# A change to a kernel

A Trainium2 kernel in raw Bass. Each change is traced through the code before it is run; then its result is given, and at the end why.

## The inputs

From the reference program:

~~~python
D_MODEL = 1024
BATCH = 1
SEQ = 256
DEPTH = 2
N_HEADS = 16
HEAD_DIM = D_MODEL // N_HEADS
D_FF = ((8 * D_MODEL // 3 + 127) // 128) * 128
CONV_WIDTH = 3
CHUNK = 64
Q_BLOCK = 128
N_A_LAYERS = DEPTH // 2
N_B_LAYERS = DEPTH - N_A_LAYERS
RMS_EPS = 1e-6
FORGET_BIAS = 3.0
N_MIXERS = 2
N_ATTN_LAYERS = (DEPTH + 1) // 2
N_REC_LAYERS = DEPTH // 2
HEAD_DIM_2 = 64
N_HEADS_2 = D_MODEL // HEAD_DIM_2
N_KV_HEADS = 2
GROUP = N_HEADS_2 // N_KV_HEADS
ATTN_WIDTH = N_HEADS_2 * HEAD_DIM_2
KV_WIDTH = N_KV_HEADS * HEAD_DIM_2
ATTN_IN = 2 * ATTN_WIDTH + 2 * KV_WIDTH
WINDOW = 128
ATTN_BLOCK = 128
ROPE_THETA = 500000.0
ROPE_DIM = HEAD_DIM_2 // 4
REC_HEADS = 8
REC_KEY_DIM = 128
REC_VALUE_DIM = D_MODEL // REC_HEADS
FORGET_DIM = REC_HEADS * REC_KEY_DIM
REC_WIDTH = REC_HEADS * REC_VALUE_DIM
REC_IN = 2 * FORGET_DIM + 2 * REC_WIDTH
REC_CHUNK = 32
NORM_EPS = 1e-6
_drawn_inputs = setup_inputs
def setup_inputs(seed=0):
    out = dict(first_inputs(seed))
    for name, value in second_inputs(seed + 1).items():
        if name != "x":
            out[name + "_2"] = value
    return out
def setup_inputs(seed=0):
    import zlib
    import numpy as np
    out = dict(_drawn_inputs(seed))
    spreads = {}
    factors = {'pre_norm_w_2': 3.141,
     'post_norm_w_2': 4.831,
     'attn_sinks_2': 5.254,
     'rec_lb_logits_2': 2.802,
     'rec_gnorm_w_2': 27.207,
     'attn_b_out_2': 8.0}
    for name, (base, spread) in spreads.items():
        noise = np.random.default_rng([zlib.crc32(name.encode()), seed]).standard_normal(out[name].shape)
        drawn = base * np.exp(spread * noise) if base else spread * noise
        out[name] = __import__('jax').numpy.asarray(drawn.astype(out[name].dtype))
    for name, factor in factors.items():
        out[name] = (out[name] * factor).astype(out[name].dtype)
    return out
~~~

## The kernel

This version passes the check below. Parts that the changes do not touch are left out, as marked.

~~~python
from contextlib import ExitStack
import numpy as np
import concourse.bass as bass
from concourse import mybir
F32 = mybir.dt.float32
F32R = mybir.dt.float32r
BF16 = mybir.dt.bfloat16
I32 = mybir.dt.int32
I8 = mybir.dt.int8
ALU = mybir.AluOpType
ACT = mybir.ActivationFunctionType
AX = mybir.AxisListType
P = 128
D = 1024
T = 256
TT = T // P
KT = D // P
H = 16
F2 = 48
DH = D // H
FF = 2816
NJ = FF // 256
# ... lines 23 to 31 left out
HL = 3
# ... lines 33 to 61 left out
def build(nc, stream, pvec, post_g, x_in, wf, bf, b_in, b_out, sinks, gnorm, pos, out):
    with ExitStack() as ctx:
        def sb(name, shape, dt=F32):
            return ctx.enter_context(nc.sbuf_tensor(name, shape, dt))
        def sem(name):
            return ctx.enter_context(nc.semaphore(name))
# ... lines 68 to 75 left out
        hn = sb("hn", [P, TT, D])
# ... lines 77 to 79 left out
        gbc = sb("gbc", [P, D])
# ... lines 81 to 86 left out
        neg_tri_r = sb("neg_tri_r", [P, P], F32R)
# ... lines 88 to 104 left out
        st = sb("st", [P, 12, 9, TT])
# ... lines 106 to 113 left out
        psD = ctx.enter_context(nc.psum_tensor("psD", [P, 4, 512], F32))
# ... lines 115 to 121 left out
        unit_done = sem("unit_done")
# ... lines 123 to 136 left out
        consts_dve = sem("consts_dve")
        act_step = sem("act_step")
        dve_step = sem("dve_step")
        pool_step = sem("pool_step")
        norm_ss = sem("norm_ss")
        norm_half = sem("norm_half")
        pre_mean = sem("pre_mean")
        norm_mean = sem("norm_mean")
        norm_scale = sem("norm_scale")
        row_scale = sem("row_scale")
# ... lines 147 to 151 left out
        rows_done = sem("rows_done")
# ... lines 153 to 155 left out
        h_new = sem("h_new")
# ... lines 157 to 208 left out
        gT_hi = oT_hi[:, 0:4, :].rearrange("p (b a) t -> p b a t", b=2)
        gT_lo = oT_lo[:, 0:4, :].rearrange("p (b a) t -> p b a t", b=2)
# ... lines 211 to 237 left out
        def o_bank(i, tt, c):
            if i in (0, 2, 4):
                return psC[:, 2 * tt + 1 - c, :]
            return psD[:, 2 * tt + c, :]
        def xpart(n, b):
            if n % 2:
                return psD[:, b, :]
            return psC[:, 2 * ((E_FIRST[n] + 1) % 2) + b, :] if b < 2 else psD[:, b - 2, :]
# ... lines 246 to 258 left out
        def _(sp):
            for tt in range(TT):
                sp.dma_start(h[:, tt, :], x_in[0, tt * P:tt * P + P, :]).then_inc(x_loaded[tt], 16)
            for u in range(EARLY):
                for q in range(4):
                    cols = slice(512 * q, 512 * q + 512)
                    sp.dma_start(raw[:, u, cols], stream[u, :, cols]).then_inc(quarter_loaded[4 * u + q], 16)
# ... lines 266 to 276 left out
            for tt in range(TT):
                for c in range(2):
                    sp.wait_ge(h_new, 2 * TT * 5 + 2 * tt + c + 1)
# ... lines 280 to 282 left out
        def _(pool):
# ... lines 284 to 301 left out
            nc.gpsimd.tensor_tensor(st[:, 0, 4, :], st[:, 0, 3, :], minus_half[:, :], ALU.pow).then_inc(row_scale, TT)
# ... lines 303 to 335 left out
            pool.dma_start(gbc[:, :], post_g[0].partition_broadcast(P)).then_inc(gbc_loaded, 16)
            def next_gain(i):
                pool.wait_ge(h_new, 2 * TT * i)
                pool.dma_start(gbc[:, :], post_g[i].partition_broadcast(P)).then_inc(gbc_loaded, 16)
# ... lines 340 to 344 left out
            def pre_scales(i):
                pool.wait_ge(pre_mean, i + 1)
                nc.gpsimd.tensor_tensor(st[:, 2 * i, 4, :], st[:, 2 * i, 3, :], minus_half[:, :], ALU.pow).then_inc(row_scale, TT)
# ... lines 348 to 362 left out
        def _(act):
# ... lines 364 to 369 left out
            def split_hi(u, slot, raw_slot, loads, peeled):
                act.wait_ge(raw_loaded[raw_slot], 16 * loads)
                if not peeled or u >= HL:
                    act.wait_ge(unit_done, u - HL + 1)
                nc.scalar.activation(w_hi[:, slot, :], raw[:, raw_slot, :], ACT.Copy).then_inc(hi_done, 1)
            def split_to(n):
                for u in range(nsplit[0], min(n, NU)):
                    split_hi(u, u % HL, u % RAW, whole_loads(u), True)
                nsplit[0] = max(nsplit[0], min(n, NU))
            def split_quarter(u, q):
                cols = slice(512 * q, 512 * q + 512)
                if q == 0:
                    assert u == nsplit[0]
                    act.wait_ge(raw_loaded[u % RAW], 16 * whole_loads(u))
                    act.wait_ge(unit_done, u - HL + 1)
                ins = nc.scalar.activation(w_hi[:, u % HL, cols], raw[:, u % RAW, cols], ACT.Copy)
# ... lines 386 to 388 left out
            def early_quarter(u, q):
                cols = slice(512 * q, 512 * q + 512)
# ... lines 391 to 394 left out
                nc.scalar.activation(w_hi[:, u, cols], raw[:, u, cols], ACT.Copy).then_inc(hi_done if q == 3 else quarter_hi, 1)
                nsplit[0] = u + 1
            def mean_square(n, tt, c, src, junk):
                nc.scalar.activation(junk, src, ACT.Square, scale=D ** -0.5,
                                     accum_out=st[:, n, c, tt:tt + 1]).then_inc(norm_ss, 1)
            def junk(tt, c):
# ... lines 401 to 406 stand in the diff
                        ins = nc.scalar.activation((oT_hi if n == 2 else xT_hi)[:, k, :], src[:, (k % 2) * T:(k % 2) * T + T], ACT.Copy,
                                                   scale=col(gain, k))
# ... lines 409 to 422 stand in the diff
                    ins = nc.scalar.activation(xT_hi[:, k, :], xpart(2, b)[:, (k % 2) * T:(k % 2) * T + T], ACT.Copy, scale=col("kv", k))
                ins.then_inc(kv_hi_done, 1)
            def post(i):
                for tt, c in post_steps(i):
                    act.wait_ge(*rows_wait(i, tt, c))
                    mean_square(2 * i + 1, tt, c, o_bank(i, tt, c), junk(tt, c))
            def chunk_wait(name, c):
                act.wait_ge(unit_done, U0[name] + 2 * c + 2)
            def evac(name, c, dst, n):
                chunk_wait(name, c)
                act.wait_ge(row_scale, TT * n + 2)
                nc.scalar.activation(dst, bank(E0[name] + c, 1), ACT.Copy, scale=st[:, 2 * n, 4, 1:2]).then_inc(chunk_freed_s, 1)
            def conv_ffn(layer):
# ... lines 436 to 440 left out
                def centre(j, par):
                    for g in range(2):
                        act.wait_ge(f["scaled"], 2 * j + g + 1)
                        for a in range(2):
                            at = PV["conv"] + layer * 176 + (2 * j + a) * 8 + g * 4
                            ins = nc.scalar.activation(cv[:, par, g, a, :], xs[:, g, a, :], ACT.Identity,
                                                       scale=pv[:, bass.ds(at + 2, 1)], bias=pv[:, bass.ds(at + 3, 1)])
                        ins.then_inc(f["centre"], 1)
                def gelu(j, par):
                    act.wait_ge(f["gate"], j + 1)
                    nc.scalar.activation(ge[:, par, :], cv[:, par, 0, :, :].rearrange("p a t -> p (a t)"),
                                         ACT.Gelu_apprx_tanh).then_inc(f["gelu"], 1)
                def gate_hi(j, par, peeled):
                    act.wait_ge(f["g"], j + 1)
                    if not peeled or j >= 2:
                        act.wait_ge(unit_done, u0 + 3 * j - 1 + (2 if peeled and j == NJ - 1 else 0))
                    nc.scalar.activation(gT_hi[:, par].rearrange("p a t -> p (a t)"), gf, ACT.Copy).then_inc(f["g_hi"], 1)
# ... lines 458 to 471 left out
                with act.Fori(0, (NJ - 5) // 2) as i:
                    for par in range(2):
                        j = 2 * i + (3 + par)
                        def split(k):
                            first = u0 + 3 * (3 + par) + k
# ... lines 477 to 486 left out
            def stick():
# ... lines 488 to 505 left out
                def values_evac(g):
                    e = E0["sb_qkv"] + 3 * g + 2
                    act.wait_ge(unit_done, u0 + 3 * g + 3)
                    act.wait_ge(row_scale, TT)
                    for tt in range(TT):
                        ins = nc.scalar.activation(vt[:, tt, 256 * g:256 * g + 256], bank(e, 0)[:, 256 * tt:256 * tt + 256], ACT.Copy,
                                                   scale=st[:, 0, 4, tt:tt + 1])
# ... lines 513 to 546 left out
            def fox():
# ... lines 548 to 552 left out
                def values_evac(g):
                    e = E0["fox_kv"] + 2 * g + 1
                    act.wait_ge(unit_done, u0 + 2 * g + 2)
                    act.wait_ge(row_scale, TT * 2 + 2)
                    for tt in range(TT):
                        ins = nc.scalar.activation(vt[:, tt, 256 * g:256 * g + 256], bank(e, 0)[:, 256 * tt:256 * tt + 256], ACT.Copy,
                                                   scale=st[:, 4, 4, tt:tt + 1])
# ... lines 560 to 571 left out
            def window():
                s = sm[1]
                u0 = U0["at_z"]
                def gate_tanh(i):
# ... lines 576 to 578 left out
                    for a in range(2):
                        nc.scalar.activation(gate_th[:, a, :], zT[:, 2 * i + a, :], ACT.Tanh, bias=half_bz[:, 2 * i + a:2 * i + a + 1],
                                             scale=0.5)
# ... lines 582 to 608 left out
            pre_squares(0, 0)
            pre(0, "sb_pre")
            pre_squares(0, 1)
# ... lines 612 to 614 left out
            nc.scalar.activation(neg_tri_r[:, :], neg_tri[:, :], ACT.Copy).then_inc(consts_act, 1)
            act.wait_ge(ones_made, 1)
            nc.scalar.activation(neg_ones_r[:, :], neg_ones[:, :], ACT.Copy).then_inc(consts_act, 1)
            split_to(5)
            stick()
# ... lines 620 to 626 stand in the diff
            split_to(U0["fox_q"] + 1)
# ... lines 628 to 634 stand in the diff
            keys_x(1)
            split_to(U0["fox_q"] + 3)
# ... lines 637 to 639 left out
            act.wait_ge(unit_done, U0["fox_q"] + 4)
# ... lines 641 to 646 left out
            settle(nc.scalar.activation(ftmp[:, 1, :], ftmp[:, 1, :], ACT.Exp, scale=-1.0))
            nc.scalar.activation(ftmp[:, 1, :], ftmp[:, 1, :], ACT.Ln, bias=1.0).then_inc(forget["ln"], 1)
            split_to(U0["fox_kv"] + 4)
            fox()
# ... lines 651 to 657 stand in the diff
            split_to(U0["at_kv"] + 1)
# ... lines 659 to 665 stand in the diff
            nc.scalar.activation(bout_hi, bout_row, ACT.Copy, scale=-1.0).then_inc(bias_split, 1)
            split_to(U0["at_z"] + 3)
            window()
# ... lines 669 to 675 stand in the diff
            act.wait_ge(rec["bound"], 1)
            nc.scalar.activation(lbv[:, 1, :], lbv[:, 0, :], ACT.Sigmoid)
            nc.scalar.activation(lbv[:, 2, :], lbv[:, 0, :], ACT.Sigmoid, scale=-1.0).then_inc(rec["bounds"], 1)
            def sigmoids(c):
# ... lines 680 to 682 left out
                nc.scalar.activation(kk[:, half], LV[:, half], ACT.Sigmoid, scale=-1.0).then_inc(rec["sigmoid"], 1)
# ... lines 684 to 687 left out
            def gate_silu(c):
                act.wait_ge(chunk_freed_v, V_FREED[E0["rec_z"] + c])
                act.wait_ge(chunk_freed_s, S_FREED[E0["rec_z"] + c])
                part = hn[:, :, 512 * c:512 * c + 512]
# ... lines 692 to 705 left out
            evac("rec_z", 0, hn[:, 1, 0:512], 5)
# ... lines 707 to 713 left out
            def out_squares(tt):
                act.wait_ge(rec["o"], tt + 1)
                for b in range(2):
                    at = tt * D + 512 * b
                    nc.scalar.activation(X[0][:, at:at + 512], psD[:, 2 * tt + b, :], ACT.Square).then_inc(rec["osq"], 1)
            def out_guess(tt):
# ... lines 720 to 722 left out
                nc.scalar.activation(rst[:, 2, r], rst[:, 1, r], ACT.Exp, scale=-0.5).then_inc(rec["oguess"], 1)
# ... lines 724 to 738 left out
        def _(dve):
# ... lines 740 to 752 left out
            def split_to(n):
                for u in range(nsplit[0], min(n, NU)):
                    split_lo(u, u % HL, u % RAW)
                nsplit[0] = max(nsplit[0], min(n, NU))
            def split_quarter(u, q):
                cols = slice(512 * q, 512 * q + 512)
# ... lines 759 to 761 left out
                ins = V.tensor_tensor(w_lo[:, u % HL, cols], raw[:, u % RAW, cols], w_hi[:, u % HL, cols].bitcast(F32), ALU.subtract)
# ... lines 763 to 765 left out
            def early_quarter(u, q):
                cols = slice(512 * q, 512 * q + 512)
# ... lines 768 to 771 left out
                V.tensor_tensor(w_lo[:, u, cols], raw[:, u, cols], w_hi[:, u, cols].bitcast(F32),
                                ALU.subtract).then_inc(lo_done if q == 3 else quarter_lo, 1)
                nsplit[0] = u + 1
            def half_mean(n, tt):
                at = slice(tt, tt + 1)
                dve.wait_ge(norm_ss, squares(n, tt, 0))
                V.tensor_scalar(st[:, n, 2, at], st[:, n, 0, at], EPS, None, ALU.add).then_inc(norm_half, 1)
            def row_mean(n, tt):
                at = slice(tt, tt + 1)
                dve.wait_ge(norm_ss, squares(n, tt, 1))
                dve.wait_ge(norm_half, TT * (n // 2) + tt + 1)
# ... lines 783 to 788 stand in the diff
                        ins = V.scalar_tensor_tensor(lo[:, k, :], xpart(n, b)[:, (k % 2) * T:(k % 2) * T + T], col(gain, k),
                                                     hi[:, k, :].bitcast(F32), ALU.mult, ALU.subtract)
# ... lines 791 to 793 left out
            def pre_means(n):
                stats = st[:, 2 * n]
                dve.wait_ge(norm_ss, squares(2 * n, 1, 1))
                V.scalar_tensor_tensor(stats[:, 3, :], stats[:, 0, :], EPS, stats[:, 1, :], ALU.add, ALU.add).then_inc(pre_mean, 1)
            def pre_diagonals(n):
# ... lines 799 to 801 left out
                for tt in range(TT):
                    V.tensor_scalar(scale_diag[:, tt * P:tt * P + P], ident[:, :], st[:, 2 * n, 4, tt:tt + 1], None,
# ... lines 804 to 807 left out
            def post(i):
                n = 2 * i + 1
                dve.wait_ge(gbc_loaded, 16 * (i + 1))
                def gain(tt, c):
# ... lines 812 to 839 stand in the diff
                dve.wait_ge(unit_done, U0[name] + 2 * c + 2)
            def evac(name, c, dst, n):
                chunk_wait(name, c)
                V.tensor_scalar(dst, bank(E0[name] + c, 0), st[:, 2 * n, 4, 0:1], None, ALU.mult).then_inc(chunk_freed_v, 1)
# ... lines 844 to 846 left out
            def evac_features(name, c, dst, scale=None, signal=None, first=0):
                chunk_wait(name, c)
                for b in range(2):
                    k = 4 * (c - first) + 2 * b
                    src, out_ = along(bank(E0[name] + c, b)), dst[:, k:k + 2, :]
                    if scale is None:
                        ins = V.tensor_tensor(out_, src, row_bc, ALU.mult)
                    else:
                        ins = V.scalar_tensor_tensor(out_, src, scale, row_bc, ALU.mult, ALU.mult)
# ... lines 856 to 858 left out
                if signal is not None:
                    dve.wait_ge(chunk_freed_v, V_FREED[E0[name] + c])
                    V.memset(st[:, 0, 3, :], 0.0).then_inc(signal, 1)
            def conv_ffn(layer):
                f, u0, e0 = ffn[layer], U0[f"ffn{layer}"], E0[f"ffn{layer}"]
                def scaled(j, e, up_done):
                    dve.wait_ge(unit_done, up_done)
                    for g in range(2):
                        V.tensor_tensor(xs[:, g], along(psC[:, 2 * (e % 2) + g, :]), row_bc, ALU.mult).then_inc(f["scaled"], 1)
                def taps(j, par):
# ... lines 869 to 884 left out
                def gate_lo(j, par):
                    dve.wait_ge(f["g_hi"], j + 1)
                    V.tensor_tensor(gT_lo[:, par].rearrange("p a t -> p (a t)"), gf,
                                    gT_hi[:, par].rearrange("p a t -> p (a t)").bitcast(F32), ALU.subtract).then_inc(f["g_lo"], 1)
# ... lines 889 to 903 left out
                with dve.Fori(0, (NJ - 5) // 2) as i:
                    for par in range(2):
                        j = 2 * i + (3 + par)
                        def split(k):
                            first = u0 + 3 * (3 + par) + k
# ... lines 909 to 919 left out
            def stick():
                s = sz
                e0, u0 = E0["sb_qkv"], U0["sb_qkv"]
                def queries(g):
                    dve.wait_ge(unit_done, u0 + 3 * g + 1)
                    V.scalar_tensor_tensor(qT[:, 2 * g:2 * g + 2, :], along(bank(e0 + 3 * g, 0)), QSCALE, row_bc, ALU.mult,
                                           ALU.mult).then_inc(chunk_freed_v, 1)
                def keys(g):
                    dve.wait_ge(unit_done, u0 + 3 * g + 2)
                    V.tensor_tensor(kT[:, 2 * g:2 * g + 2, :], along(bank(e0 + 3 * g + 1, 0)), row_bc, ALU.mult).then_inc(chunk_freed_v, 1)
                def keep(p):
# ... lines 931 to 935 left out
                    if p == 6:
                        dve.wait_ge(unit_done, u0 + 12)
# ... lines 938 to 986 left out
            def fox_keys(g):
                dve.wait_ge(unit_done, U0["fox_kv"] + 2 * g + 1)
# ... lines 989 to 1017 left out
            def keys_and_values():
                e = E0["at_kv"]
                dve.wait_ge(unit_done, U0["at_kv"] + 1)
# ... lines 1021 to 1050 left out
            def window():
                s = sm[1]
                u0 = U0["at_z"]
                def gate_rows(i):
                    dve.wait_ge(unit_done, u0 + i + 1)
                    V.tensor_tensor(zT[:, 2 * i:2 * i + 2, :], along(bank(E0["at_z"] + i, 0)), row_bc, ALU.mult).then_inc(gate["z"], 1)
                    dve.wait_ge(gate["z"], i + 1)
                    V.memset(st[:, 0, 3, :], 0.0).then_inc(chunk_freed_v, 1)
# ... lines 1059 to 1112 left out
                out_lo(5)
                pair_max(1, 7)
                split_to(u0 + 8)
# ... lines 1116 to 1121 stand in the diff
                dve.wait_ge(pos_loaded, 16)
                settle(V.tensor_copy(pos_f[:, :], pos_i[:, :]))
                inv_freq = np.float32(ROPE_THETA) ** (-(np.arange(ROPE_HALF, dtype=np.float32) * np.float32(2.0) / np.float32(2 * ROPE_HALF)))
# ... lines 1125 to 1147 left out
            pre_means(0)
            pre_diagonals(0)
            split_to(3)
            pre_spread(0)
            stick()
# ... lines 1153 to 1159 stand in the diff
            pre_spread(1)
# ... lines 1161 to 1167 stand in the diff
            keys_x(0)
            keys_x(1)
# ... lines 1170 to 1190 left out
            V.tensor_copy(neg_f_all[0:F2, 0:P], neg_f[0:F2, 0:P].bitcast(F32)).then_inc(forget["cum"], 1)
            fox_keys(0)
# ... lines 1193 to 1199 stand in the diff
            pre_spread(3)
# ... lines 1201 to 1207 stand in the diff
            pre_spread(4)
            dve.wait_ge(bias_loaded, 32)
# ... lines 1210 to 1218 left out
            copy_turned(0)
            split_to(U0["at_z"] + 1)
# ... lines 1221 to 1227 stand in the diff
            split_to(U0["rec_f"] + 3)
            pre_spread(5)
# ... lines 1230 to 1259 left out
            tiles = sc_diag.rearrange("p (g t) -> p g t", t=P)
# ... lines 1261 to 1317 left out
            def gain_gate(c):
                dve.wait_ge(rec["silu"], c + 3)
                part = hn[:, :, 512 * c:512 * c + 512].rearrange("p t (h v) -> p t h v", v=P)
                gain = gn_bc[:, :].unsqueeze(1).unsqueeze(1).to_broadcast([P, TT, 4, P])
                V.tensor_tensor(part, part, gain, ALU.mult).then_inc(rec["gate"], 1)
# ... lines 1323 to 1332 left out
            def out_gate(tt):
# ... lines 1334 to 1345 left out
                og = X[1][:, tt * D:tt * D + D].rearrange("p (h v) -> p h v", v=P)
# ... lines 1347 to 1365 left out
        def _(pe):
            MM = nc.tensor.matmul
            def product3(out, lhs, rhs, start, stop):
                MM(out, lhs[0], rhs[0], start=start, stop=False, skip_group_check=True)
                MM(out, lhs[0], rhs[1], start=False, stop=False, skip_group_check=True)
                return MM(out, lhs[1], rhs[0], start=False, stop=stop, skip_group_check=True)
            def stay_warm(out, count, constant):
                for _ in range(count):
                    MM(out, constant[:, :], constant[:, :], start=True, stop=True, skip_group_check=True)
            def turn(n):
                if n == 0:
# ... lines 1377 to 1383 stand in the diff
                        if n and k % 4 == 0:
                            pe.wait_ge(h_new, 2 * (TT * (n - 1) + tt) + k // 4 + 1)
                        at = (k % 2) * T + tt * P
                        nc.tensor.transpose(xpart(n, k // 2)[:, at:at + P], h[:, tt, k * P:k * P + P], ident[:, :]).then_inc(xT_turned, 1)
                if n % 2:
                    stay_warm(bank(E_FIRST[n], 0)[:, 0:P], 3, neg_tri_r)
                elif n:
                    stay_warm(psD[:, 3, 0:P], 3, neg_tri_r)
                else:
                    stay_warm(psD[:, 3, 0:P], 2, ident)
# ... lines 1394 to 1406 left out
            def features_half(u, uslot, e, half, xt):
                hi = w_hi[:, uslot, :].rearrange("p (k n) -> p k n", k=4)
                lo = w_lo[:, uslot, :].rearrange("p (k n) -> p k n", k=4)
# ... lines 1410 to 1417 left out
                ins.then_inc(unit_done, 1)
            def features_first(u0, e, xt, n):
                for half in range(2):
                    u = u0 + half
                    hi, lo = (a(u).rearrange("p (k n) -> p k n", k=4) for a in (unit_hi, unit_lo))
# ... lines 1423 to 1441 left out
                    ins.then_inc(unit_done, 1)
# ... lines 1443 to 1454 left out
            def token_rows(u, out, half, tt, xt):
                hi = unit_hi(u).rearrange("p (k n) -> p k n", k=4)
                lo = unit_lo(u).rearrange("p (k n) -> p k n", k=4)
# ... lines 1458 to 1462 left out
            def tokens_half(u, outs, half, xt):
# ... lines 1464 to 1466 left out
                ins.then_inc(unit_done, 1)
            def narrow_first(u, e, xt, n):
                hi, lo = (a(u).rearrange("p (k n) -> p k n", k=KT) for a in (unit_hi, unit_lo))
                pe.wait_ge(lo_done, u + 1)
                for tt in range(TT):
                    out, rows = bank(e, tt)[:, 0:256], slice(tt * P, tt * P + P)
                    for b in range(4):
# ... lines 1474 to 1482 left out
                        for k in (2 * b, 2 * b + 1):
                            ins = MM(out, xt[1][:, k, rows], hi[:, k, :], start=False, stop=(k == KT - 1), skip_group_check=True)
                ins.then_inc(unit_done, 1)
# ... lines 1486 to 1491 left out
            def quartered(u, e, xt):
                hi, lo = (a(u).rearrange("p (k n) -> p k n", k=KT) for a in (unit_hi, unit_lo))
                outs_ = [bank(e, 0)[:, a * T:a * T + T] for a in range(2)]
                for b in range(4):
# ... lines 1496 to 1503 left out
                    for k in (2 * b, 2 * b + 1):
                        for a, out in enumerate(outs_):
                            MM(out, hi[:, k, a * P:a * P + P], xt[0][:, k, :], start=(k == 0 and a == 0), stop=False, skip_group_check=True)
                            MM(out, lo[:, k, a * P:a * P + P], xt[0][:, k, :], start=False, stop=False, skip_group_check=True)
                    if u == 0:
                        x_lo_wait(0, b)
                    for k in (2 * b, 2 * b + 1):
                        for a, out in enumerate(outs_):
                            ins = MM(out, hi[:, k, a * P:a * P + P], xt[1][:, k, :], start=False, stop=(k == KT - 1), skip_group_check=True)
                ins.then_inc(unit_done, 1)
            def conv_ffn(layer):
# ... lines 1515 to 1534 stand in the diff
                    if j >= 2:
                        pe.wait_ge(f["scaled"], 2 * (j - 1))
                    else:
                        wait_banks(e)
                    if j == 0:
                        features_first(u, e, xt, pre_n)
                        return
# ... lines 1542 to 1548 stand in the diff
                    down_peeled(j - 1, u0 + 3 * j + 1)
                with pe.Fori(0, (NJ - 5) // 2) as i:
                    for par in range(2):
                        j0 = 3 + par
                        first = u0 + 3 * j0 - 1
# ... lines 1554 to 1565 stand in the diff
                    wait_banks(e)
                    pe.wait_ge(lo_done, u + 1)
                hi, lo = (w(u).rearrange("p (k n) -> p k n", k=KT) for w in (unit_hi, unit_lo))
                out = bank(e, 0)[:, a * T:a * T + T]
                for k in range(4 * half, 4 * half + 4):
                    ins = product3(out, (hi[:, k, a * P:a * P + P], lo[:, k, a * P:a * P + P]), (xT_hi[:, k, :], xT_lo[:, k, :]),
                                   start=(k == 0 and a == 0), stop=(k == KT - 1))
                if part == 3:
                    ins.then_inc(unit_done, 1)
            def tokens_piece(e, u, part):
# ... lines 1576 to 1579 left out
                hi, lo = (w(u).rearrange("p (k n) -> p k n", k=KT) for w in (unit_hi, unit_lo))
                out = bank(e, 0)[:, 256 * tt:256 * tt + 256]
                rows = slice(tt * P, tt * P + P)
                for k in range(4 * half, 4 * half + 4):
                    ins = product3(out, (xT_hi[:, k, rows], xT_lo[:, k, rows]), (hi[:, k, :], lo[:, k, :]),
                                   start=(k == 0 and tt == 0), stop=(k == KT - 1))
                if part == 3:
                    ins.then_inc(unit_done, 1)
            def out_piece(i, u0, c, tt, tiles, first):
                u = u0 + (2 if tiles[0] >= 4 else 0) + c
                pe.wait_ge(lo_done, u + 1)
                hi, lo = (w(u).rearrange("p (k n) -> p k n", k=4) for w in (unit_hi, unit_lo))
                rows = slice(tt * P, tt * P + P)
                for k in tiles:
# ... lines 1594 to 1599 stand in the diff
                for r in range(2):
                    for b in range(3):
                        cols = slice(P * b, P * b + P)
                        ins = nc.tensor.transpose(psD[:, 2 * (p % 2) + r, cols], pair_p[p % 3][:, r, cols], ident[:, :])
                ins.then_inc(s["turned"], 1)
            def outs(w, p):
# ... lines 1606 to 1610 left out
                first = [(p // 4 if w else 2 * p + r) * DH for r in range(2)]
                for r in range(2):
                    MM(o[r], vt[:, 0, first[r]:first[r] + DH], pair_pT[w][p % 2][:, r, 0:T], start=True, stop=False, skip_group_check=True)
                for r in range(2):
                    ins = MM(o[r][:, P:T], vt[:, 1, first[r]:first[r] + DH], pair_pT[w][p % 2][:, r, T:384], start=False, stop=True,
# ... lines 1616 to 1623 left out
            def stick():
# ... lines 1625 to 1649 left out
                def outs_(p):
# ... lines 1651 to 1654 left out
                    first = [(2 * p + r) * DH for r in range(2)]
# ... lines 1656 to 1663 left out
                def piece(c, tt, tiles):
                    return out_piece(0, uo, c, tt, tiles, True)
# ... lines 1666 to 1691 left out
                piece(0, 1, (2, 3)).then_inc(unit_done, 1)
# ... lines 1693 to 1697 left out
                piece(1, 0, (2, 3))
                steps(55)
# ... lines 1700 to 1717 stand in the diff
                e0, u0, uo = E0["fox_kv"], U0["fox_kv"], U0["fox_o"]
                def keys(g, part):
# ... lines 1720 to 1735 left out
                def piece(c, tt, tiles):
                    return out_piece(2, uo, c, tt, tiles, True)
# ... lines 1738 to 1784 left out
                turn_probs(0, 6)
                out_ready(4)
                piece(0, 0, (2, 3))
                piece(0, 1, (2, 3)).then_inc(unit_done, 1)
# ... lines 1789 to 1793 left out
                turn_probs(0, 7)
                piece(1, 0, (2, 3))
                piece(1, 1, (2, 3)).then_inc(unit_done, 1)
# ... lines 1797 to 1812 stand in the diff
                def gate_piece(i, part):
                    features_piece(E0["at_z"] + i, uz + i, part)
                def bias_rows(c):
                    pe.wait_ge(bias_split, 2)
                    for tt in range(TT):
                        for part, first in ((bout_hi, True), (bout_lo, False)):
                            MM(o_bank(4, tt, c), neg_ones_r[0:1, :], part[:, 512 * c:512 * c + 512], start=first, stop=False,
                               skip_group_check=True)
                def piece(c, tt, tiles):
                    return out_piece(4, uo, c, tt, tiles, False)
# ... lines 1823 to 1860 left out
                turn_probs(1, 2)
# ... lines 1862 to 1866 left out
                turn_probs(1, 3)
# ... lines 1868 to 1875 left out
                turn_probs(1, 4)
# ... lines 1877 to 1884 left out
                turn_probs(1, 5)
                piece(0, 1, (2, 3)).then_inc(unit_done, 1)
                piece(1, 0, (2, 3))
                outs(1, 5)
                piece(1, 1, (2, 3)).then_inc(unit_done, 1)
                logits(7)
# ... lines 1891 to 1911 stand in the diff
            stick()
            turn(1)
# ... lines 1914 to 1986 left out
            for name, c in (("rec_i", 0), ("rec_i", 1), ("rec_z", 0), ("rec_z", 1)):
                e = E0[name] + c
                wait_banks(e)
                for half in range(2):
                    u = U0[name] + 2 * c + half
                    pe.wait_ge(lo_done, u + 1)
                    for tt in range(TT):
                        ins = token_rows(u, bank(e, tt), half, tt, xt)
                        if tt:
                            ins.then_inc(unit_done, 1)
# ... lines 1997 to 2012 left out
            for u, half, tt in ((0, 0, 0), (1, 1, 0), (2, 0, 0), (0, 0, 1), (1, 1, 1), (2, 0, 1), (3, 1, 0), (3, 1, 1)):
# ... lines 2014 to 2016 left out
                if tt:
                    ins.then_inc(unit_done, 1)
                elif u == 3:
                    ins.then_inc(rows_done, 1)
# ... lines 2021 to 2034 left out
def ffn_units(up, down):
    cols = np.stack([up[:, :FF].reshape(D, NJ, 256), up[:, FF:].reshape(D, NJ, 256)], axis=2)
# ... lines 2037 to 2081 left out
~~~

## The check

Each version is built for the chip and then run in the instruction-level simulator with its race detector on. The run must end, and the outputs must be finite and agree with the reference within bounds. A version can fail by a data race, a semaphore race, a deadlock, NaN or inf, wrong values, a read of memory that it has not written, or a refusal by the build. The simulator fills memory that was never written with NaN and refuses most reads of bytes that still belong to an earlier tile.

## Change 1, to the kernel above

~~~diff
--- before.py
+++ after.py
@@ -401,6 +401,8 @@
                 return kT[:, 4 * tt:4 * tt + 4, :].rearrange("p k t -> p (k t)")[:, 512 * c:512 * c + 512]
             def pre(n, gain):
                 for b in range(4):
+                    if n and b == 1:
+                        pre_square(n, 1, 1)
                     act.wait_ge(xT_turned, KT * TT * n + KT + 2 * b + 2)
                     src = xpart(n, b)
                     for k in (2 * b, 2 * b + 1):
@@ -409,14 +411,16 @@
                     ins.then_inc(xT_hi_done, 1)
                     if n == 0:
                         early_quarter(0, b)
-            def pre_squares(n, tt):
+            def pre_square(n, tt, c):
                 if n == 0:
                     act.wait_ge(x_loaded[tt], 16)
+                else:
+                    act.wait_ge(h_new, 2 * TT * (n - 1) + 2 * tt + c + 1)
+                nc.scalar.activation(junk(tt, c), h[:, tt, 512 * c:512 * c + 512], ACT.Square, scale=D ** -0.5,
+                                     accum_out=st[:, 2 * n, c, tt:tt + 1]).then_inc(norm_ss, 1)
+            def pre_squares(n, tt):
                 for c in range(2):
-                    if n:
-                        act.wait_ge(h_new, 2 * TT * (n - 1) + 2 * tt + c + 1)
-                    nc.scalar.activation(junk(tt, c), h[:, tt, 512 * c:512 * c + 512], ACT.Square, scale=D ** -0.5,
-                                         accum_out=st[:, 2 * n, c, tt:tt + 1]).then_inc(norm_ss, 1)
+                    pre_square(n, tt, c)
             def keys_x(b):
                 act.wait_ge(xT_lo_done, xt_base(2) + b + 1)
                 for k in (2 * b, 2 * b + 1):
@@ -620,7 +624,7 @@
             split_to(U0["ffn0"] + 1)
             post(0)
             pre_squares(1, 0)
-            pre_squares(1, 1)
+            pre_square(1, 1, 0)
             pre(1, "ffn_pre0")
             split_to(U0["ffn0"] + 3)
             conv_ffn(0)
@@ -628,7 +632,7 @@
             exp_and_ln()
             post(1)
             pre_squares(2, 0)
-            pre_squares(2, 1)
+            pre_square(2, 1, 0)
             pre(2, "fox_pre")
             split_to(U0["fox_q"] + 2)
             keys_x(0)
@@ -651,7 +655,7 @@
             split_to(U0["ffn1"] + 1)
             post(2)
             pre_squares(3, 0)
-            pre_squares(3, 1)
+            pre_square(3, 1, 0)
             pre(3, "ffn_pre1")
             split_to(U0["ffn1"] + 3)
             conv_ffn(1)
@@ -659,7 +663,7 @@
             act.preload_act_table_set("exp_and_others")
             post(3)
             pre_squares(4, 0)
-            pre_squares(4, 1)
+            pre_square(4, 1, 0)
             pre(4, "at_pre")
             split_to(U0["at_kv"] + 3)
             act.wait_ge(bias_loaded, 32)
@@ -669,7 +673,7 @@
             split_to(U0["rec_f"] + 1)
             post(4)
             pre_squares(5, 0)
-            pre_squares(5, 1)
+            pre_square(5, 1, 0)
             pre(5, "rec_pre")
             split_to(U0["rec_f"] + 3)
             split_to(U0["rec_f"] + 3)
@@ -783,6 +787,8 @@
                 V.tensor_tensor(st[:, n, 3, at], st[:, n, 1, at], st[:, n, 2, at], ALU.add).then_inc(norm_mean, 1)
             def pre(n, gain):
                 for b in range(4):
+                    if n and b == 1:
+                        pre_means(n)
                     dve.wait_ge(xT_hi_done, xt_base(n) + b + 1)
                     for k in (2 * b, 2 * b + 1):
                         hi, lo = (oT_hi, oT_lo) if n == 2 else (xT_hi, xT_lo)
@@ -812,28 +818,38 @@
                     cols = slice(512 * c, 512 * c + 512)
                     dve.wait_ge(norm_ss, squares(n, tt, c))
                     V.tensor_tensor(hn[:, tt, cols], o_bank(i, tt, c), gbc[:, cols], ALU.mult)
-                    if c == 0:
-                        half_mean(n, tt)
-                    else:
-                        row_mean(n, tt)
                 def update(tt, c):
                     cols = slice(512 * c, 512 * c + 512)
                     dve.wait_ge(norm_scale, TT * i + tt + 1)
                     V.scalar_tensor_tensor(h[:, tt, cols], hn[:, tt, cols], st[:, n, 4, tt:tt + 1], h[:, tt, cols], ALU.mult,
                                            ALU.add).then_inc(h_new, 1)
-                gain(0, 0)
-                if i in (1, 3, 4):
-                    gain(0, 1)
-                    update(0, 0)
+                if i == 5:
+                    gain(0, 0)
+                    half_mean(n, 0)
                     gain(1, 0)
-                    gain(1, 1)
-                    update(0, 1)
-                else:
-                    gain(1, 0)
+                    half_mean(n, 1)
+                    row_mean(n, 0)
                     gain(0, 1)
                     update(0, 0)
                     update(0, 1)
+                    row_mean(n, 1)
                     gain(1, 1)
+                    update(1, 0)
+                    update(1, 1)
+                    return
+                gain(0, 0)
+                half_mean(n, 0)
+                row_mean(n, 0)
+                gain(0, 1)
+                update(0, 0)
+                update(0, 1)
+                if i != 4:
+                    gain(1, 0)
+                half_mean(n, 1)
+                row_mean(n, 1)
+                if i == 4:
+                    gain(1, 0)
+                gain(1, 1)
                 update(1, 0)
                 update(1, 1)
             def chunk_wait(name, c):
@@ -1116,6 +1132,7 @@
                 normalize(1, 7)
                 gated(6)
                 out_lo(6)
+                split_to(u0 + 9)
                 gated(7)
                 out_lo(7)
             def rope_angles():
@@ -1153,7 +1170,6 @@
             dve.wait_ge(small_loaded, 16 * 6)
             split_to(U0["ffn0"] + 1)
             post(0)
-            pre_means(1)
             pre(1, "ffn_pre0")
             pre_diagonals(1)
             split_to(U0["ffn0"] + 3)
@@ -1161,7 +1177,6 @@
             conv_ffn(0)
             split_to(U0["fox_q"] + 1)
             post(1)
-            pre_means(2)
             pre(2, "fox_pre")
             pre_diagonals(2)
             split_to(U0["fox_q"] + 2)
@@ -1193,7 +1208,6 @@
             fox()
             split_to(U0["ffn1"] + 1)
             post(2)
-            pre_means(3)
             pre(3, "ffn_pre1")
             pre_diagonals(3)
             split_to(U0["ffn1"] + 3)
@@ -1201,7 +1215,6 @@
             conv_ffn(1)
             split_to(U0["at_kv"] + 1)
             post(3)
-            pre_means(4)
             pre(4, "at_pre")
             pre_diagonals(4)
             split_to(U0["at_kv"] + 3)
@@ -1221,7 +1234,6 @@
             window()
             split_to(U0["rec_f"] + 1)
             post(4)
-            pre_means(5)
             pre(5, "rec_pre")
             pre_diagonals(5)
             split_to(U0["rec_f"] + 3)
@@ -1377,7 +1389,7 @@
                     pe.wait_ge(ident_made, 1)
                 for tt in range(TT):
                     if n and tt:
-                        stay_warm(xpart(n, 3)[:, T + P:2 * T], 16, neg_tri_r)
+                        stay_warm(xpart(n, 3)[:, T + P:2 * T], 10, neg_tri_r)
                     for k in range(KT):
                         if n == 0 and k == 0:
                             pe.wait_ge(x_loaded[tt], 16)
@@ -1515,20 +1527,21 @@
                 f, u0, e0 = ffn[layer], U0[f"ffn{layer}"], E0[f"ffn{layer}"]
                 xt = (xT_hi, xT_lo)
                 pre_n = 1 + 2 * layer
-                def down(d, u, uslot, par, first, last):
+                def down_part(d, u, uslot, par, tt, c, first=False, last=False):
                     hi = w_hi[:, uslot, :].rearrange("p (k n) -> p k n", k=2)
                     lo = w_lo[:, uslot, :].rearrange("p (k n) -> p k n", k=2)
                     pe.wait_ge(lo_done, u + 1)
                     pe.wait_ge(f["g_lo"], d + 1)
+                    for k in range(2):
+                        ins = product3(psD[:, 2 * tt + c, :],
+                                       (gT_hi[:, par, k, tt * P:tt * P + P], gT_lo[:, par, k, tt * P:tt * P + P]),
+                                       (hi[:, k, 512 * c:512 * c + 512], lo[:, k, 512 * c:512 * c + 512]),
+                                       start=(first and k == 0), stop=(last and k == 1))
+                    return ins
+                def down(d, u, uslot, par, first):
                     for tt in range(TT):
                         for c in range(2):
-                            for k in range(2):
-                                ins = product3(psD[:, 2 * tt + c, :],
-                                               (gT_hi[:, par, k, tt * P:tt * P + P], gT_lo[:, par, k, tt * P:tt * P + P]),
-                                               (hi[:, k, 512 * c:512 * c + 512], lo[:, k, 512 * c:512 * c + 512]),
-                                               start=(first and k == 0), stop=(last and k == 1))
-                            if last and (tt, c) != (1, 1):
-                                ins.then_inc(rows_done, 1)
+                            ins = down_part(d, u, uslot, par, tt, c, first)
                     ins.then_inc(unit_done, 1)
                 def up(j, u):
                     e = e0 + j
@@ -1542,7 +1555,7 @@
                     for half in range(2):
                         features_half(u + half, (u + half) % HL, e, half, xt)
                 def down_peeled(j, u):
-                    down(j, u, u % HL, j % 2, j == 0, j == NJ - 1)
+                    down(j, u, u % HL, j % 2, j == 0)
                 up(0, u0)
                 for j in range(1, 3):
                     up(j, u0 + 3 * j - 1)
@@ -1554,12 +1567,22 @@
                         pe.wait_ge(f["scaled"], 4 * i + 2 * (j0 - 1))
                         for half in range(2):
                             features_half(first + half + 6 * i, (first + half) % HL, e0 + j0, half, xt)
-                        down(2 * i + (j0 - 1), first + 2 + 6 * i, (first + 2) % HL, (j0 - 1) % 2, False, False)
+                        down(2 * i + (j0 - 1), first + 2 + 6 * i, (first + 2) % HL, (j0 - 1) % 2, False)
                 u = u0 + 3 * NJ - 7
                 up(NJ - 2, u)
                 up(NJ - 1, u + 2)
-                for i in range(3):
-                    down_peeled(NJ - 3 + i, u + 4 + i)
+                down_peeled(NJ - 3, u + 4)
+                def last_two(i, tt, c):
+                    d = NJ - 2 + i
+                    return down_part(d, u + 5 + i, (u + 5 + i) % HL, d % 2, tt, c, last=(i == 1))
+                for c in range(2):
+                    last_two(0, 0, c)
+                last_two(0, 1, 0)
+                for c in range(2):
+                    last_two(1, 0, c).then_inc(rows_done, 1)
+                last_two(0, 1, 1).then_inc(unit_done, 1)
+                last_two(1, 1, 0).then_inc(rows_done, 1)
+                last_two(1, 1, 1).then_inc(unit_done, 1)
             def features_piece(e, u, part):
                 a, half = part // 2, part % 2
                 if part == 0:
@@ -1594,6 +1617,14 @@
                     ins = product3(o_bank(i, tt, c), (oT_hi[:, k, rows], oT_lo[:, k, rows]), (hi[:, k % 4, :], lo[:, k % 4, :]),
                                    start=(first and k == 0), stop=(k == KT - 1))
                 return ins
+            def last_pieces(piece, second_rows):
+                for c in range(2):
+                    piece(c, 0, (7,)).then_inc(rows_done, 1)
+                for tiles in second_rows[:-1]:
+                    for c in range(2):
+                        piece(c, 1, tiles)
+                for c in range(2):
+                    piece(c, 1, second_rows[-1]).then_inc(unit_done, 1)
             def turn_probs(w, p):
                 s = sm[w]
                 pe.wait_ge(s["norm"], p + 1)
@@ -1700,18 +1731,13 @@
                 piece(1, 1, (2, 3)).then_inc(unit_done, 1)
                 out_ready(6)
                 piece(0, 0, (4, 5))
-                piece(0, 1, (4, 5))
+                piece(1, 0, (4, 5))
                 steps(58)
-                piece(1, 0, (4, 5))
-                piece(1, 1, (4, 5))
                 out_ready(7)
-                for tt in range(TT):
-                    for c in range(2):
-                        piece(c, tt, (6,))
+                piece(0, 0, (6,))
+                piece(1, 0, (6,))
                 out_ready(8)
-                for tt in range(TT):
-                    for c in range(2):
-                        piece(c, tt, (7,)).then_inc(unit_done if tt else rows_done, 1)
+                last_pieces(piece, [(4, 5), (6, 7)])
             def fox():
                 s = sm[0]
                 pe.wait_ge(consts_pool, N_CONSTS)
@@ -1797,16 +1823,12 @@
                 outs(0, 7)
                 out_ready(6)
                 for c in range(2):
-                    for tt in range(TT):
-                        piece(c, tt, (4, 5))
+                    piece(c, 0, (4, 5))
                 out_ready(7)
-                for tt in range(TT):
-                    for c in range(2):
-                        piece(c, tt, (6,))
+                for c in range(2):
+                    piece(c, 0, (6,))
                 out_ready(8)
-                for tt in range(TT):
-                    for c in range(2):
-                        piece(c, tt, (7,)).then_inc(unit_done if tt else rows_done, 1)
+                last_pieces(piece, [(4, 5), (6, 7)])
             def window():
                 s = sm[1]
                 uz, uo = U0["at_z"], U0["at_o"]
@@ -1891,21 +1913,17 @@
                 out_ready(6)
                 piece(0, 0, (4, 5))
                 turn_probs(1, 6)
+                piece(1, 0, (4, 5))
                 piece(0, 1, (4, 5))
-                piece(1, 0, (4, 5))
                 outs(1, 6)
-                piece(1, 1, (4, 5))
-                turn_probs(1, 7)
                 out_ready(7)
                 piece(0, 0, (6,))
+                turn_probs(1, 7)
                 piece(1, 0, (6,))
                 outs(1, 7)
-                piece(0, 1, (6,))
-                piece(1, 1, (6,))
+                piece(1, 1, (4, 5))
                 out_ready(8)
-                for tt in range(TT):
-                    for c in range(2):
-                        piece(c, tt, (7,)).then_inc(unit_done if tt else rows_done, 1)
+                last_pieces(piece, [(6, 7)])
             xt = (xT_hi, xT_lo)
             ot = (oT_hi, oT_lo)
             turn(0)
~~~

### Trace

1. Hunks in order.
- ACT `pre`/`pre_square`: the square of `h` (1,1) moves between b=0 and b=1; touches `junk` (in `kT`), `st`, `norm_ss`, `h_new`.
- ACT call sites, n=1..5: `pre_squares(n, 1)` becomes `pre_square(n, 1, 0)`.
- DVE `pre`: `pre_means(n)` runs at b==1; the five calls before `pre` go.
- DVE `post`: `half_mean`/`row_mean` leave `gain`; new orders touch `hn`, `st`, `norm_half`, `norm_mean`, `norm_scale`, `h_new`.
- DVE `window`: adds `split_to(u0 + 9)`.
- PE `turn`: 10 warm matmuls, not 16.
- PE `conv_ffn`: `down_part`, with the last two down units interleaved in psD; `rows_done`, `unit_done`.
- PE `last_pieces` and reordered output pieces in stick, fox and window.

2. Moved square. Could ACT and DVE wait on each other? For n=1, ACT squares (0,0), (0,1), (1,0), does b=0 after `xT_turned` >= 16+8+2=26, then squares (1,1) after `h_new` >= 4. DVE at b=0 needs only `xT_hi_done` for b=0, then `pre_means(1)` waits `squares(2, 1, 1)`, which ACT issues before its b=1 wait. The four squares keep their relative order, so the `norm_ss` counts hold. `pre_diagonals` still follows `pre`. Both waits are met.

3. Warm matmuls. For n=2 the target is `xpart(2,3)` = psD bank 1, columns 384:512. The earlier tt=0, k>=4 transposes waited for the second `h_new`, which follows `gain(0,1)`, so bank 1 has been read. Ten matmuls use the same location and no new signal.

4. FFN tail, NJ=11, u=u0+26. Units: down 8 = u0+30, down 9 = u0+31, down 10 = u0+32. Does interleaving need a later release? Down 10 needs `lo_done` u0+33. Its ACT split waits `unit_done` >= u0+32-3+1 = u0+30. `gate_hi(10)` waits u0+3*10-1+2 = u0+31, so down 8 must be complete, and `down_peeled(NJ-3, u + 4)` comes first. Neither visible wait needs down 9. Slots of u0+31 and u0+32 differ modulo 3; `gT` parities are 1 and 0.

5. Tail signals. The order is d9 on banks 0,1,2; d10 on 0,1 with `rows_done` +2; d9 on bank 3 with `unit_done` +1; d10 on bank 2 with `rows_done` +1; d10 on bank 3 with `unit_done` +1. That is three and two, as before. Every d9 part precedes its unit's increment, and each bank gets d9 before d10. Matmuls complete in order per the Trainium skill's TensorE page, so a signalled bank is final while PE writes other banks.

6. Attention pieces. In fox, c=0,1 at tt=0 get tiles 4,5 then 6 then 7. At tt=1 they get (4,5), then (6,7) with `unit_done`. Each row receives 4..7 once. In window, tt=1 gets (4,5) for both c before `last_pieces(piece, [(6, 7)])`. In stick, tt=0 has 4,5,6, then 7, and tt=1 has all four. `rows_done` is +2 and `unit_done` +2, c=0 before c=1. Stick's `piece(1, 0, (4, 5))` now precedes `steps(58)`; where DVE splits that unit is in omitted lines.

7. `split_to(u0 + 9)`. DVE now needs the high part of unit u0+8 before `gated(7)`. ACT's printed `split_to(U0["rec_f"] + 1)` stands after its `window()`. If that were its first split of this unit, ACT's last output conversion and DVE would wait on each other. ACT's window middle (lines 582 to 608) is omitted and redundant split calls do exist, so no hang follows from printed text. The slot release for u0+8 needs `unit_done` u0+6, met by `piece(1, 1, (2, 3))`.

8. `post` statistics. For i=0, `half_mean(1,0)` gives `norm_half` 1 and `row_mean(1,0)` waits 1; the second pair gives and waits 2. `row_mean(n,0)` waits for the ACT square (0,1), which no later DVE instruction feeds. `norm_mean` increments stay tt=0 then tt=1. These counts close.

9. `hn` between gain and update. Who orders the `hn` write before its read? Previously `gain(0,1)` ended by calling `row_mean`, whose instruction followed the multiply and carried `.then_inc(norm_mean, 1)`; Pool turned it into `norm_scale`, and `update` waits `norm_scale`. So the wait covered the `hn` write. Now the order is `row_mean(n, 0)`, `gain(0, 1)`, `update(0, 0)`, `update(0, 1)`. `norm_scale` >= 1 can arrive from a `row_mean` completed before `gain(0,1)` even starts.

10. Is another wait between them? `gain` has only `dve.wait_ge(norm_ss, ...)` before its `V.tensor_tensor(hn[:, tt, cols], ...)` and no increment after it. Both updates wait on the same `norm_scale` value; `h_new` is not waited by DVE here. Thus `update(0,1)` reads `hn[:, 0, 512:1024]` with nothing after its writer. The tt=1 side repeats this: `row_mean(n, 1)`, `gain(1, 1)`, `update(1, 0)`, `update(1, 1)`; at i=4 `gain(1, 0)` is also after `row_mean`. At i=5 both second halves are affected.

11. Does queue order close it? The Trainium skill's VectorE page says the drain does not make a same-engine read-after-write safe and that a compiler wants a semaphore; it also measured that one intervening DVE op removes the stale read. Here `update(0,0)` intervenes, so silicon values would probably be right. The check, however, looks for an ordering edge. The kernel itself puts one on `half_mean` to `row_mean` through `norm_half`, even where a gain lay between, and on other self-dependencies through `settle`. The uncovered `hn` accesses have no such edge.

12. Weighing. The FFN tail and piece reorders keep counts; the extra split has an unseen partner. The printed fault is the missing edge from `gain` to `update` on `hn`, met first in `post(0)` on every schedule. The forecast is a reported race on `hn`, with doubt over whether an intervening instruction satisfies the detector.

Verdict before the run: it fails with a data race (chance of passing: 35 in 100).

### Result

The version failed with a data race.

~~~text
RaceCondition: Single-core race (core 0)
READ(hn) without proper synchronization with prior op WRITE(hn) which is DVE instruction #98, but this READ is only synchronized with DVE instructions through #97.
Prior Instruction I-1828 : DVE TensorTensor wait:S[norm_ss]>=6 out=[dt.float32@hn_set+512:[[2048, 128], [1, 512]]] in=[dt.float32@psC_set:[[2048, 128], [1, 512]], dt.float32@gbc_set+512:[[1024, 128], [1, 512]]] op=AluOpType.mult 
Current Instruction I-1832 : DVE TensorScalarPtr wait:S[norm_scale]>=1 out=[dt.float32@h_set+512:[[2048, 128], [1, 512]]] in=[dt.float32@hn_set+512:[[2048, 128], [1, 512]], dt.float32@st_set+26:[[216, 128], [1, 1]], dt.float32@h_set+512:[[2048, 128], [1, 512]]] op0=AluOpType.mult reverse0=False op1=AluOpType.add reverse1=False apply_transpose=False is_tensor_scalar_addr=False is_scalar_tensor_tensor=True is_tensor_tensor_scan=False negate_second_output=False  update:S[h_new]++1
~~~

## Trying a fix

Steps 9 and 10 already found this. Write I-1828, DVE #98, is `gain(0, 1)` in `post(0)`; read I-1832 is `update(0, 1)`, whose `norm_scale` wait reaches only #97, `row_mean(1, 0)`. Every `gain` needs its own completion count, so the early statistics can stay.

~~~diff
--- before.py
+++ after.py
@@ -143,4 +143,5 @@
         pre_mean = sem("pre_mean")
         norm_mean = sem("norm_mean")
+        gain_mult = sem("gain_mult")
         norm_scale = sem("norm_scale")
         row_scale = sem("row_scale")
@@ -815,11 +816,14 @@
                 n = 2 * i + 1
                 dve.wait_ge(gbc_loaded, 16 * (i + 1))
+                gains = []
                 def gain(tt, c):
                     cols = slice(512 * c, 512 * c + 512)
                     dve.wait_ge(norm_ss, squares(n, tt, c))
-                    V.tensor_tensor(hn[:, tt, cols], o_bank(i, tt, c), gbc[:, cols], ALU.mult)
+                    V.tensor_tensor(hn[:, tt, cols], o_bank(i, tt, c), gbc[:, cols], ALU.mult).then_inc(gain_mult, 1)
+                    gains.append((tt, c))
                 def update(tt, c):
                     cols = slice(512 * c, 512 * c + 512)
                     dve.wait_ge(norm_scale, TT * i + tt + 1)
+                    dve.wait_ge(gain_mult, 2 * TT * i + len(gains))
                     V.scalar_tensor_tensor(h[:, tt, cols], hn[:, tt, cols], st[:, n, 4, tt:tt + 1], h[:, tt, cols], ALU.mult,
                                            ALU.add).then_inc(h_new, 1)
~~~

Each `post` adds four to `gain_mult`. Updates of row tile 0 wait for two gains past `2 * TT * i`, or three at `i == 5`; those of row tile 1 wait for four. Every counted gain precedes its wait on DVE, so the new waits cannot deadlock. The added semaphore is a small risk. The larger doubt is `split_to(u0 + 9)`, whose partner is left out and which the first race could have hidden. Chance of passing: 77 in 100.

The patched version passed the check.

The pass confirms the cure in the simulator; the patched version was not run on a chip. The count covers all six `post` calls but over-orders: `update(0, 0)` also waits for `gain(0, 1)`, and `update(1, 0)` for `gain(1, 1)`, whose halves of `hn` they do not read. "Every `gain` needs its own completion count" is false: `c == 0` gains precede their `row_mean`, except `gain(1, 0)` at `i == 4`.

## Why change 1 failed

The race message shows what the check asks here: a VectorE read needs a synchronised edge to the VectorE write before it. Before the change, `row_mean` ended `gain(tt, 1)`, so its increment covered `hn`.

On a chip, `update(0, 0)` lies between writer and reader. The VectorE page says the drain alone is no fence, but measured that one intervening DVE op removes the stale read. Harm is thus unlikely; not run.

The trace in hindsight. The forecast was right, by the right cause. Steps 9 and 10 decided it. Step 11 rightly said that an intervening op makes silicon likely correct while the checker wants an edge; the result settles step 12's doubt about the detector.

Step 9's Pool link from `norm_mean` to `norm_scale` rested on left-out lines; the message, which syncs the `norm_scale` wait through #97, agrees with it. Steps 6 and 7 left the splits of stick's unit and in ACT's window open, because those lines are left out. The patched version keeps the piece orders and `split_to(u0 + 9)`, so neither causes a hang in the simulator. By the code, `gain(0, 1)` and `gain(1, 1)` at every i, and `gain(1, 0)` at i=4, were uncovered, and the patch covers them all.

To carry over. When an instruction that carries an increment is moved ahead of another write on its engine, recheck every later reader of that write that was ordered only by this increment: a wait before the reader must be fed, directly or through another engine, by a compute instruction or an explicit drain at or after the writer, or, for a reader on the same engine, an explicit drain must stand between the two. The check asks this of a VectorE reader of a VectorE write too, even where another op lies between.
